# Weight prefetch across the r/k/v input projections, scheduling of the RWKV front stage, and tail PSUM alternation

A Trainium2 kernel in Tile, reviewed for correctness before it was run.

## The reference

~~~python
import math
import jax, jax.numpy as jnp
from jax import lax
import numpy as np
D_MODEL = 1024
BATCH = 1
SEQ = 1024
DEPTH = 1
RWKV_WIDTH = D_MODEL // 2
RWKV_HEAD = 64
RWKV_HEADS = RWKV_WIDTH // RWKV_HEAD
DECAY_RANK = 64
AAA_RANK = 64
GATE_RANK = 128
RWKV_SPLITS = (RWKV_WIDTH, 2 * RWKV_WIDTH, 3 * RWKV_WIDTH,
               3 * RWKV_WIDTH + DECAY_RANK, 3 * RWKV_WIDTH + DECAY_RANK + AAA_RANK)
N_RWKV_COLS = 3 * RWKV_WIDTH + DECAY_RANK + AAA_RANK + GATE_RANK
LNX_EPS = 64e-5
S5_WIDTH = D_MODEL // 2
S5_GROUP = 16
S5_GROUPS = S5_WIDTH // S5_GROUP
S5_STATE = 64
STEP_MIN = 1e-3
STEP_MAX = 1e-1
N_IN_COLS = N_RWKV_COLS + S5_WIDTH + 2 * D_MODEL
D_FF = 256 * ((8 * D_MODEL // 3 + 255) // 256)
CONV_WIDTH = 3
NORM_EPS = 1e-6
kernel_name = 'hybrid_rwkv7_s5_gated_merge_convffn'
def rms_norm(x, g):
    xf = x.astype(jnp.float32)
    y = xf * lax.rsqrt(jnp.mean(xf * xf, axis=-1, keepdims=True) + NORM_EPS)
    return y.astype(x.dtype) * g
def token_shift(p, mu):
    prev = jnp.pad(p, ((0, 0), (1, 0), (0, 0)))[:, :-1]
    return p + (prev - p) * mu
def wkv7_scan(r, decay, k, v, a_vec, b_vec):
    bsz, _, nh, n = r.shape
    def step(S, inp):
        r_t, w_t, k_t, v_t, a_t, b_t = inp
        sa = jnp.einsum('bhij,bhj->bhi', S, a_t)
        S = (S * w_t[:, :, None, :] + sa[..., None] * b_t[:, :, None, :]
             + v_t[..., None] * k_t[:, :, None, :])
        return S, jnp.einsum('bhij,bhj->bhi', S, r_t)
    xs = tuple(jnp.moveaxis(t, 1, 0) for t in (r, decay, k, v, a_vec, b_vec))
    S0 = jnp.zeros((bsz, nh, n, n), jnp.float32)
    _, ys = lax.scan(step, S0, xs)
    return jnp.moveaxis(ys, 0, 1)
def rwkv7_branch(p, mu, w0, w2, a0, a2, g2, k_k, k_a, r_k, lnx_w, lnx_b):
    dtype = p.dtype
    f32 = jnp.float32
    bsz, L, _ = p.shape
    p = token_shift(p.astype(f32), mu.astype(f32))
    r, k, v, wd, ad, gd = jnp.split(p, RWKV_SPLITS, axis=-1)
    w = -jax.nn.softplus(-(w0 + jnp.tanh(wd) @ w2)) - 0.5
    decay = jnp.exp(-jnp.exp(w))
    a = jax.nn.sigmoid(a0 + ad @ a2)
    g = jax.nn.sigmoid(gd) @ g2
    hs = (bsz, L, RWKV_HEADS, RWKV_HEAD)
    kk = (k * k_k).reshape(hs)
    kk = kk / jnp.maximum(jnp.linalg.norm(kk, axis=-1, keepdims=True), 1e-12)
    k = k * (1.0 + (a - 1.0) * k_a)
    rh, kh, vh = r.reshape(hs), k.reshape(hs), v.reshape(hs)
    ah = a.reshape(hs)
    y = wkv7_scan(rh, decay.reshape(hs), kh, vh, -kk, kk * ah)
    mean = jnp.mean(y, axis=-1, keepdims=True)
    var = jnp.mean(jnp.square(y - mean), axis=-1, keepdims=True)
    y = ((y - mean) * lax.rsqrt(var + LNX_EPS)).reshape(bsz, L, RWKV_WIDTH) * lnx_w + lnx_b
    bonus = jnp.sum(rh * kh * r_k, axis=-1, keepdims=True) * vh
    y = (y + bonus.reshape(bsz, L, RWKV_WIDTH)) * g
    return y.astype(dtype)
def s5_combine(left, right):
    a_i, b_i = left
    a_j, b_j = right
    return a_j * a_i, a_j * b_i + b_j
def s5_branch(u, a_re, a_im, b_re, b_im, c_re, c_im, d, log_step, w_glu, b_glu):
    f32 = jnp.float32
    bsz, L, _ = u.shape
    lam = lax.complex(a_re.astype(f32), a_im.astype(f32))
    dt = jnp.exp(log_step.astype(f32))[:, None]
    a_bar = jnp.exp(lam * dt)
    b_bar = ((a_bar - 1.0) / lam)[..., None] * lax.complex(b_re.astype(f32), b_im.astype(f32))
    c = lax.complex(c_re.astype(f32), c_im.astype(f32))
    ug = u.astype(f32).reshape(bsz, L, S5_GROUPS, S5_GROUP)
    bu = jnp.einsum('gpc,blgc->blgp', b_bar, ug.astype(jnp.complex64))
    a_elems = jnp.broadcast_to(a_bar, (1, L, S5_GROUPS, S5_STATE))
    _, states = lax.associative_scan(s5_combine, (a_elems, bu), axis=1)
    y = jnp.real(jnp.einsum('gcp,blgp->blgc', c, states)) + d.astype(f32).reshape(S5_GROUPS, S5_GROUP) * ug
    y = jax.nn.gelu(y.reshape(bsz, L, S5_WIDTH)).astype(u.dtype)
    return y * jax.nn.sigmoid(y @ w_glu + b_glu)
def conv_ffn(h, w_up, conv_w, conv_b, w_down):
    L = h.shape[1]
    z = h @ w_up
    zp = jnp.pad(z, ((0, 0), (CONV_WIDTH - 1, 0), (0, 0)))
    z = conv_b + sum(conv_w[j] * zp[:, j:j + L] for j in range(CONV_WIDTH))
    gate, val = jnp.split(z, 2, axis=-1)
    return (jax.nn.gelu(gate) * val) @ w_down
def setup_inputs(seed: int = 0) -> dict:
    key = jax.random.key(seed)
    ks = jax.random.split(key, 40)
    f32 = jnp.float32
    Ld, W, G, P, C, F = DEPTH, RWKV_WIDTH, S5_GROUPS, S5_STATE, S5_GROUP, D_FF
    def nrm(k, shape, scale):
        return jax.random.normal(k, shape, f32) * scale
    def gain(k, shape):
        return 1.0 + 0.05 * jax.random.normal(k, shape, f32)
    n = jnp.arange(P, dtype=f32)
    return {
        'x': nrm(ks[0], (BATCH, SEQ, D_MODEL), 1.0),
        'norm_mix_pre': gain(ks[1], (Ld, D_MODEL)),
        'norm_mix_post': gain(ks[2], (Ld, D_MODEL)),
        'norm_ffn_pre': gain(ks[3], (Ld, D_MODEL)),
        'norm_ffn_post': gain(ks[4], (Ld, D_MODEL)),
        'w_in': nrm(ks[5], (Ld, D_MODEL, N_IN_COLS), D_MODEL ** -0.5),
        'b_gate': nrm(ks[6], (Ld, 2 * D_MODEL), 0.02),
        'rwkv_shift_mu': jax.random.uniform(ks[7], (Ld, N_RWKV_COLS), f32, 0.0, 1.0),
        'rwkv_w0': jax.random.uniform(ks[8], (Ld, W), f32, -6.0, -1.0),
        'rwkv_w2': nrm(ks[9], (Ld, DECAY_RANK, W), 0.1 * DECAY_RANK ** -0.5),
        'rwkv_a0': nrm(ks[10], (Ld, W), 0.1),
        'rwkv_a2': nrm(ks[11], (Ld, AAA_RANK, W), 0.1 * AAA_RANK ** -0.5),
        'rwkv_g2': nrm(ks[12], (Ld, GATE_RANK, W), GATE_RANK ** -0.5),
        'rwkv_k_k': 0.85 + 0.05 * jax.random.normal(ks[13], (Ld, W), f32),
        'rwkv_k_a': gain(ks[14], (Ld, W)),
        'rwkv_r_k': nrm(ks[15], (Ld, RWKV_HEADS, RWKV_HEAD), 0.3),
        'rwkv_lnx_w': gain(ks[16], (Ld, W)),
        'rwkv_lnx_b': nrm(ks[17], (Ld, W), 0.02),
        's5_a_re': -0.5 + 0.01 * jax.random.normal(ks[18], (Ld, G, P), f32),
        's5_a_im': math.pi * n + 0.01 * jax.random.normal(ks[19], (Ld, G, P), f32),
        's5_b_re': nrm(ks[20], (Ld, G, P, C), (2 * C) ** -0.5),
        's5_b_im': nrm(ks[21], (Ld, G, P, C), (2 * C) ** -0.5),
        's5_c_re': nrm(ks[22], (Ld, G, C, P), P ** -0.5),
        's5_c_im': nrm(ks[23], (Ld, G, C, P), P ** -0.5),
        's5_d': nrm(ks[24], (Ld, S5_WIDTH), 1.0),
        's5_log_step': jax.random.uniform(ks[25], (Ld, G), f32, math.log(STEP_MIN), math.log(STEP_MAX)),
        's5_w_glu': nrm(ks[26], (Ld, S5_WIDTH, S5_WIDTH), S5_WIDTH ** -0.5),
        's5_b_glu': nrm(ks[27], (Ld, S5_WIDTH), 0.02),
        'w_branch_rwkv': nrm(ks[28], (Ld, W, D_MODEL), W ** -0.5),
        'w_branch_s5': nrm(ks[29], (Ld, S5_WIDTH, D_MODEL), S5_WIDTH ** -0.5),
        'w_out': nrm(ks[30], (Ld, D_MODEL, D_MODEL), D_MODEL ** -0.5),
        'ffn_w_up': nrm(ks[31], (Ld, D_MODEL, 2 * F), D_MODEL ** -0.5),
        'ffn_conv_w': nrm(ks[32], (Ld, CONV_WIDTH, 2 * F), CONV_WIDTH ** -0.5),
        'ffn_conv_b': nrm(ks[33], (Ld, 2 * F), 0.02),
        'ffn_w_down': nrm(ks[34], (Ld, F, D_MODEL), F ** -0.5),
    }
def reference(x, norm_mix_pre, norm_mix_post, norm_ffn_pre, norm_ffn_post, w_in, b_gate,
              rwkv_shift_mu, rwkv_w0, rwkv_w2, rwkv_a0, rwkv_a2, rwkv_g2, rwkv_k_k, rwkv_k_a,
              rwkv_r_k, rwkv_lnx_w, rwkv_lnx_b, s5_a_re, s5_a_im, s5_b_re, s5_b_im, s5_c_re,
              s5_c_im, s5_d, s5_log_step, s5_w_glu, s5_b_glu, w_branch_rwkv, w_branch_s5, w_out,
              ffn_w_up, ffn_conv_w, ffn_conv_b, ffn_w_down):
    for l in range(DEPTH):
        h = rms_norm(x, norm_mix_pre[l])
        proj = h @ w_in[l]
        p_rwkv = proj[..., :N_RWKV_COLS]
        u_s5 = proj[..., N_RWKV_COLS:N_RWKV_COLS + S5_WIDTH]
        gates = jax.nn.sigmoid(proj[..., N_RWKV_COLS + S5_WIDTH:] + b_gate[l])
        g_rwkv, g_s5 = jnp.split(gates, 2, axis=-1)
        o_rwkv = rwkv7_branch(p_rwkv, rwkv_shift_mu[l], rwkv_w0[l], rwkv_w2[l], rwkv_a0[l],
                              rwkv_a2[l], rwkv_g2[l], rwkv_k_k[l], rwkv_k_a[l], rwkv_r_k[l],
                              rwkv_lnx_w[l], rwkv_lnx_b[l]) @ w_branch_rwkv[l]
        o_s5 = s5_branch(u_s5, s5_a_re[l], s5_a_im[l], s5_b_re[l], s5_b_im[l], s5_c_re[l],
                         s5_c_im[l], s5_d[l], s5_log_step[l], s5_w_glu[l], s5_b_glu[l]) @ w_branch_s5[l]
        mixed = (g_rwkv * o_rwkv + g_s5 * o_s5) @ w_out[l]
        x = x + rms_norm(mixed, norm_mix_post[l])
        h = rms_norm(x, norm_ffn_pre[l])
        f = conv_ffn(h, ffn_w_up[l], ffn_conv_w[l], ffn_conv_b[l], ffn_w_down[l])
        x = x + rms_norm(f, norm_ffn_post[l])
    return x
_drawn_inputs = setup_inputs
def setup_inputs(seed=0):
    import zlib
    import numpy as np
    out = dict(_drawn_inputs(seed))
    spreads = {}
    factors = {'b_gate': 8.0,
     'rwkv_w2': 8.0,
     'rwkv_lnx_b': 4.523,
     's5_a_re': 200.0,
     's5_b_glu': 8.0,
     'ffn_conv_b': 3.498,
     's5_a_im': 34.624,
     's5_b_re': 47.568,
     's5_b_im': 47.296,
     's5_c_re': 47.68,
     's5_c_im': 47.44,
     's5_log_step': 37.888}
    for name, (base, spread) in spreads.items():
        noise = np.random.default_rng([zlib.crc32(name.encode()), seed]).standard_normal(out[name].shape)
        drawn = base * np.exp(spread * noise) if base else spread * noise
        out[name] = __import__('jax').numpy.asarray(drawn.astype(out[name].dtype))
    for name, factor in factors.items():
        out[name] = (out[name] * factor).astype(out[name].dtype)
    return out
~~~

## The kernel before

This version passed the check below.

Parts that the change does not touch are left out, as marked.

~~~python
import math
from contextlib import ExitStack
import numpy as np
import concourse.bass as bass
import concourse.tile as tile
from concourse import mybir
F32 = mybir.dt.float32
F32R = mybir.dt.float32r
I32 = mybir.dt.int32
AF = mybir.ActivationFunctionType
ALU = mybir.AluOpType
AX = mybir.AxisListType
PSUM = bass.MemoryType.PSUM
DRAM = bass.MemoryType.DRAM
D = 1024
T = 1024
NK = D // 128
NH = 8
HD = 64
FT = 22
CDEC = math.exp(-0.5)
MAGIC = 1.5 * 2.0 ** 23
TWO_PI = 2.0 * math.pi
HS = (slice(0, 64), slice(64, 128))
SIN_SCALE = 6.2831845
VEC = {}
# ... lines 27 to 33 left out
NVEC = _o
CST = {}
# ... lines 36 to 40 left out
NCST = _o
# ... lines 42 to 60 left out
class Kern:
    def __init__(self, tc, a, out, dbg=None):
        self.tc, self.nc, self.a, self.out = tc, tc.nc, a, out
        self.dbg = dbg or {}
        self.n = 0
        tc.cur_priority += 1000000
# ... lines 67 to 72 left out
    def t4(self, shape):
        return self.s5p.tile(list(shape), F32, tag="T4", name=self.nm("t4"), bufs=NT4)
    def t2(self, dt=F32, shape=(128, 512)):
        return self.work.tile(list(shape), dt, tag="T2", name=self.nm("t2"))
    def ev(self, shape=(128, 512)):
        return self.evp.tile(list(shape), F32, tag="ev", name=self.nm("ev"))
    def mmp(self):
        return self.ps.tile([128, 1024], F32, tag="mm", name=self.nm("mm"), bufs=2)
    def gmp(self):
        if self.tail:
            self.flip = not self.flip
            return self.mmp()[:, 0:512] if self.flip else self.chp()
        return self.ps.tile([128, 512], F32, tag="gm", name=self.nm("gm"), bufs=self.ngm)
    def rp(self, shape=(128, 512)):
        return self.ps.tile(list(shape), F32, tag="rp", name=self.nm("rp"), bufs=2)
    def chp(self, par=None):
        tag = "ch" if par is None else f"ch{par}"
        return self.ps.tile([128, 512], F32, tag=tag, name=self.nm("ch"), bufs=2)
    def chk(self, bufs=2):
        return self.psx.tile([128, 1024], F32, tag="chk", name=self.nm("chk"), bufs=bufs)
    def chb(self):
        return self.psx.tile([128, 512], F32, tag="chb", name=self.nm("chb"), bufs=2)
# ... lines 95 to 100 left out
    def rsqrt(self, x, n, tag):
        nc = self.nc
        V = nc.vector
        y = self.small.tile([128, n], F32, tag=tag + "y", name=self.nm("rsy"), bufs=2)
        h = self.small.tile([128, n], F32, tag=tag + "h", name=self.nm("rsh"), bufs=2)
# ... lines 106 to 113 left out
    def load_w(self, *srcs):
        nc = self.nc
        wh, wl = [], []
        with self.tc.high_priority(HPW):
            for src in srcs:
                for o in range(0, src.shape[1], 512):
                    n = min(512, src.shape[1] - o)
                    h = self.wp.tile([128, 512], F32R, tag="wh", name=self.nm("wh"), bufs=NWH)
                    l = self.wp.tile([128, 512], F32R, tag="wl", name=self.nm("wl"), bufs=NWL)
                    f = self.wp.tile([128, 512], F32, tag="wf", name=self.nm("wf"), bufs=NWF)
                    nc.sync.dma_start(f[:, :n], src[:, o:o + n])
                    nc.scalar.copy(h[:, :n], f[:, :n])
                    nc.vector.tensor_tensor(l[:, :n], f[:, :n], h[:, :n].bitcast(F32), ALU.subtract)
                    wh.append(h)
                    wl.append(l)
        return wh, wl
    def mm3_steps(self, ps, w, wk, xh, xl, ks=None, first=True, last=True):
        wh, wl = w
        ks = list(ks or range(len(xh)))
        for k in ks:
            j = wk + k
# ... lines 135 to 143 left out
    def skewed(self, tiles, xs, ks, late):
# ... lines 145 to 147 left out
        for p, (w, _) in zip(ps, tiles):
            yield from self.mm3_steps(p, w, 0, xh, xl, ks[:-late], last=False)
        for p, (w, use) in zip(ps, tiles):
            yield from self.mm3_steps(p, w, 0, xh, xl, ks[-late:], first=False)
            use(p)
    def mm3(self, *args):
        for _ in self.mm3_steps(*args):
            pass
    def drive(self, lanes):
        lanes = [[prio, gen, 0.0] for prio, gen in lanes]
        while lanes:
            for lane in lanes:
                prio, gen, ready = lane
                if self.fill and not self.pause and self.credit < 0:
                    continue
                if ready() if callable(ready) else ready <= self.now:
# ... lines 164 to 172 left out
            else:
                if not self.background():
                    t = [x[2] for x in lanes if not callable(x[2])]
                    assert t, "no lane can run"
                    self.now = min(t)
    def background(self):
        while self.fill and not self.pause:
            with self.tc.high_priority(self.fill_prio):
                c = next(self.fill[0], None)
            if c is not None:
                self.now += c
                self.credit = min(self.credit + c, CREDIT)
# ... lines 185 to 187 left out
    def drain(self, done=None):
        while not (done and done()) and self.background():
            pass
    def split(self, hi, lo, x, eng=None):
        self.nc.scalar.copy(hi, x)
        (eng or self.nc.vector).tensor_tensor(lo, x, hi.bitcast(F32), ALU.subtract)
    def split_half(self, hi, lo, x, eng=None):
        self.nc.scalar.mul(hi, x, 0.5)
        self.nc.vector.scalar_tensor_tensor(lo, x, 0.5, hi.bitcast(F32), ALU.mult, ALU.subtract)
    def hsplit(self, x, k, hp, half=False, eng=None):
        hi = hp.tile([128, 512], F32R, tag=f"hh{k}", name=self.nm("hh"), bufs=1)
        lo = hp.tile([128, 512], F32R, tag=f"hl{k}", name=self.nm("hl"), bufs=1)
        (self.split_half if half else self.split)(hi, lo, x, eng or self.nc.vector)
        return hi, lo
    def sumsq(self, ss, sq, first):
# ... lines 203 to 205 left out
    def tm(self):
        return self.nrt.tile([128, 512], F32, tag="Tm", name=self.nm("tm"), bufs=NTM)
    def tx(self):
        return self.nrm.tile([128, 512], F32, tag="Tx", name=self.nm("tx"), bufs=NTX)
    def square_into(self, acc, x):
        sq = self.tm()
        self.nc.scalar.activation(sq, x, AF.Square)
        if acc is not None:
            self.nc.vector.tensor_tensor(sq, sq, acc, ALU.add)
        return sq
    def rstd(self, ss, eps, scale):
        v = self.small.tile([128, 4], F32, tag="rv", name=self.nm("rv"), bufs=2)
# ... lines 218 to 223 left out
    def setup(self):
        nc = self.nc
        self.vecs = self.const.tile([128, NVEC], F32, name="vecs")
        self.csts = self.const.tile([128, NCST], F32, name="csts")
        nc.gpsimd.dma_start(self.csts[:, 0:128], self.a["cst"][:, 0:128])
        nc.gpsimd.dma_start(self.vecs, self.a["vec"])
        self.ones1 = self.const.tile([128, 1], F32, name="ones1")
        nc.gpsimd.memset(self.ones1, 1.0)
        self.last = self.const.tile([128, 14], F32, name="last")
        self.edge = self.const.tile([128, 4 * FT], F32, name="edge")
        self.hpi = self.const.tile([128, 1], F32, name="hpi")
        nc.gpsimd.memset(self.hpi, math.pi / 2)
        o, n = VEC["mu"]
        self.mu1 = self.const.tile([128, n], F32, name="mu1")
        nc.vector.tensor_scalar(self.mu1, self.vecs[:, o:o + n], -1.0, 1.0, ALU.mult, ALU.add)
        self.hb = {}
        for name in ("b_gate", "w0", "a0", "b_glu"):
            o, n = VEC[name]
            t = self.const.tile([128, n], F32, name="hb_" + name)
# ... lines 243 to 245 left out
        self.ka_h = self.const.tile([128, n], F32, name="ka_h")
        self.ka_1 = self.const.tile([128, n], F32, name="ka_1")
        nc.vector.tensor_scalar(self.ka_h, self.vecs[:, o:o + n], 0.5, None, ALU.mult)
        nc.vector.tensor_scalar(self.ka_1, self.vecs[:, o:o + n], -0.5, 1.0, ALU.mult, ALU.add)
    def s5_setup(self):
# ... lines 251 to 254 left out
        with self.tc.tile_pool(reuse_waits="tile", name="s5tmp", bufs=1) as pool:
            def sm(n=32, dt=F32):
                return pool.tile([128, n], dt, name=self.nm("sm"))
# ... lines 258 to 318 left out
            PI_ = 3.1415925
# ... lines 320 to 351 left out
            s["fh"] = c.tile([128, 32], F32, name="s5fh")
            s["fl"] = c.tile([128, 32], F32, name="s5fl")
# ... lines 354 to 361 left out
            def halves(top, bot, name):
                y = c.tile([128, 32], F32, name=name)
# ... lines 364 to 372 left out
            s["rho"] = c.tile([128, 32], F32, name="s5rho")
            V.tensor_tensor(s["rho"], r4, r4, ALU.mult)
            ar = c.tile([128, 9, 32], F32, name="s5ar")
            ai = c.tile([128, 9, 32], F32, name="s5ai")
# ... lines 377 to 380 left out
            for w in (1, 2, 4):
# ... lines 382 to 384 left out
                t1 = pool.tile([128, w, 32], F32, name=self.nm("pw"))
                t2 = pool.tile([128, w, 32], F32, name=self.nm("pw"))
# ... lines 387 to 389 left out
                t1 = pool.tile([128, w, 32], F32, name=self.nm("pw"))
                t2 = pool.tile([128, w, 32], F32, name=self.nm("pw"))
# ... lines 392 to 395 left out
            q1 = c.tile([128, 9, 32], F32, name="s5q1")
            q2 = c.tile([128, 9, 32], F32, name="s5q2")
# ... lines 398 to 402 left out
            s["d"] = c.tile([16, 32], F32, name="s5d")
            nc.sync.dma_start(s["d"], a["s5_d"])
    def s5_load(self, b):
        g8 = slice(b * 8, b * 8 + 8)
        self.s5w[b] = []
        for n, j in (("s5_b", 0), ("s5_b", 1), ("s5_c", 0), ("s5_c", 1)):
            t = self.s5c.tile([128, 8, 16], F32, tag=f"{n}{j}", name=self.nm(n), bufs=2)
            self.nc.sync.dma_start(t, self.a[n][j, :, g8, :])
            self.s5w[b].append(t)
    def s5_tables(self, b, d):
# ... lines 413 to 419 left out
        def small():
            return self.s5p.tile([128, 8, 16], F32, tag="sml", bufs=6, name=self.nm("sml"))
# ... lines 422 to 436 left out
        ca = self.s5p.tile([128, 8, 9, 16], F32, tag="ca", name=self.nm("ca"), bufs=2)
        ct = self.s5p.tile([128, 8, 9, 16], F32, tag="ct", name=self.nm("ct"))
        cb = self.s5p.tile([128, 8, 9, 16], F32, tag="cb", name=self.nm("cb"), bufs=2)
# ... lines 440 to 445 left out
        ct2 = self.s5p.tile([128, 8, 9, 16], F32, tag="ct", name=self.nm("ct"))
# ... lines 447 to 450 left out
        wT = self.s5p.tile([128, 8, 3, 64], F32, tag="wT", name=self.nm("wT"))
# ... lines 452 to 457 left out
        kpad = self.s5p.tile([16, 8, 15, 16], F32, tag="kpad", name=self.nm("kpad"))
        G.memset(kpad[:, :, 0:7, :], 0.0)
        ps = self.chk().rearrange("p (g n) -> p g n", n=128)
        for g in range(8):
            mm(ps[0:16, g], bb[:, g, :], ca[:, g, 0:8, :], start=g % 4 == 0, stop=True, skip_group_check=True)
        A.copy(kpad[:, :, 7:15, :], ps[0:16].rearrange("p g (j c) -> p g j c", c=16))
        dg = self.s5p.tile([16, 8, 16], F32, tag="dg", name=self.nm("dg"))
        o, _ = CST["ident"]
# ... lines 466 to 487 left out
    def s5_batch(self, b, d, ys):
# ... lines 489 to 514 left out
        for g in range(8):
            mm(ps[:, g], toep[:, g], u8[:, g, :], start=g % 4 == 0, stop=False, skip_group_check=True)
            mm(ps[:, g], ca[:, g, 1:9, :], z[:, g, :], start=False, stop=False, skip_group_check=True)
            mm(ps[:, g], cb[:, g, 1:9, :], rot[:, g, :], start=False, stop=True, skip_group_check=True)
        A.copy(y8, ps)
        for th in range(2):
            A.dma_start(ys[th].rearrange("c g j n -> j c g n"), y8[:, :, th * 64:th * 64 + 64])
        yield 5.4, 0
    def rwkv_setup(self):
        nc = self.nc
        self.S = [self.rk.tile([128, 2, 64], F32, name=f"S{g}") for g in range(2)]
        for g in range(2):
            nc.gpsimd.memset(self.S[g], 0.0)
    def tg(self, tag, bufs, shape=(128, 512), dt=F32, pool=None):
        return (pool or self.rk).tile(list(shape), dt, tag=tag, name=self.nm(tag), bufs=bufs)
    def rwkv_tiles(self, d, g, th):
# ... lines 531 to 537 left out
        d["md"] = self.dram.tile([2, 2, 16, 32, 32], F32, tag="md", name=self.nm("md"), bufs=3)
        d["bv"] = self.dram.tile([2, 128, 512], F32, tag="bv", name=self.nm("bv"), bufs=3)
    def rwkv_front(self, d, u):
# ... lines 541 to 553 left out
            return t
        k, tz, ta, r = (ld(x) for x in (self.RKV[4 + p], self.TZ[p], self.TA[p], self.RKV[p]))
        self.squared = A.activation(kk, k, AF.Square, scale=self.vec("k_k", p))
        yield 0, T_LD
        yield 0, lambda: not self.leveling
        st = self.rp((128, 4, 2))
        for tb in range(4):
            mm(st[:, tb], kk[:, tb * 128:(tb + 1) * 128], self.cst("ones_bd")[:, 0:128:64], start=tb == 0, stop=True,
               skip_group_check=True)
        sv = self.small.tile([128, 8], F32, tag="sv", name=self.nm("sv"), bufs=2)
# ... lines 564 to 566 left out
        if self.levelled is not None:
            self.tc.add_manual_dep(scan.ins, self.levelled.ins.name, ORDER)
# ... lines 569 to 574 left out
        V.tensor_tensor(tk, tk, k, ALU.mult)
        for h, sl in enumerate(HS):
            V.tensor_tensor(ar1[h], c64(r)[sl], pe[sl, :, 1:65], ALU.mult)
            V.tensor_tensor(bk1[h], c64(tk)[sl], c64(tz)[sl], ALU.mult)
        yield 0.9, T_KN, 1.5
        kb = self.rp()
        A.copy(c64(yb), y.unsqueeze(2).to_broadcast([128, 8, 64]))
        for tb in range(4):
            nc.tensor.transpose(kb[:, tb * 128:(tb + 1) * 128], yb[:, tb * 128:(tb + 1) * 128], self.cst("ident"))
        V.scalar_tensor_tensor(kk, k, self.vec("k_k", p), kb, ALU.mult, ALU.mult)
        for h, sl in enumerate(HS):
            V.scalar_tensor_tensor(ar0[h], c64(kk)[sl], -1.0, pe[sl, :, 0:64], ALU.mult, ALU.mult)
        V.scalar_tensor_tensor(kk, ta, 1.0, kk, ALU.add, ALU.mult)
        for h, sl in enumerate(HS):
            V.scalar_tensor_tensor(bk0[h], c64(kk)[sl], 0.5, c64(tz)[sl], ALU.mult, ALU.mult)
        v = ld(self.RKV[8 + p], G)
        yield 0.5, T_BK
        gm = [self.cst("gmask")[:, x].unsqueeze(1).to_broadcast([128, 4, 128]) for x in (slice(0, 128), slice(64, 192))]
        for q in range(2):
            yield 0, lambda: self.now >= self.masked
            self.masked = self.now + 1.8 + T_GR
            ps = [self.rp((128, 4, 128)) for h in range(2)]
# ... lines 597 to 614 left out
    def rwkv_nat(self, d):
# ... lines 616 to 621 left out
        for u in range(2):
            v = d["v"][u]
            for q in range(2):
                ps = self.rp((128, 4, 128))
                for c in range(4):
                    nc.tensor.transpose(ps[:, c], d["bk"][:, u, 4 * q + c], ident)
                A.copy(d["bkn"][:, u, 4 * q:4 * q + 4], ps)
                yield 0.5, 0
                ps = self.rp((128, 4, 128))
# ... lines 631 to 637 left out
                for h in range(2):
                    A.copy(d["UV"][HS[1 - h], 4 * q:4 * q + 4, h, u], ps[HS[1 - h], :, HS[h]])
                yield 0.5, 0.8
    def rwkv_inv(self, d):
        nc, V, A = self.nc, self.nc.vector, self.nc.scalar
        mt = self.tg("mt", 1, (128, 2, 1024), pool=self.rka)
        x = self.tg("x", 1, (128, 2, 8, 32), pool=self.rka)
        for rr in range(4):
            nc.gpsimd.dma_start(mt[32 * rr:32 * rr + 32], d["md"].rearrange("u b c q t -> (b c) u (q t)"))
        A.copy(x, self.cst("xinit").rearrange("p (s t) -> p s t", t=32).unsqueeze(1).to_broadcast([128, 2, 8, 32]))
        mt = mt.rearrange("p u (q t) -> p u q t", t=32)
        for q in range(31):
            ns, m = q // 4 + 1, 31 - q
            tm = self.tg("tm", 1, (128, 256), pool=self.rka)
            tv = tm[:, :2 * ns * m].rearrange("p (u s t) -> p u s t", t=m, u=2)
            V.tensor_tensor(tv, x[:, :, 0:ns, q:q + 1].to_broadcast([128, 2, ns, m]),
                            mt[:, :, q:q + 1, q + 1:32].to_broadcast([128, 2, ns, m]), ALU.mult)
            V.tensor_tensor(x[:, :, 0:ns, q + 1:32], x[:, :, 0:ns, q + 1:32], tv, ALU.add)
        xds = self.dram.tile([32, 2, 8, 4, 32], F32, tag="xd", name=self.nm("xd"), bufs=2)
# ... lines 657 to 665 left out
    def rwkv_level(self, d):
        A, V = self.nc.scalar, self.nc.vector
# ... lines 668 to 691 left out
    def rwkv_chain(self, d):
# ... lines 693 to 704 left out
        def keep(pg):
            t = self.small.tile([128, 2, 64], F32, tag="p1", name=self.nm("p1"), bufs=2)
            A.copy(t, pg)
            return t
        _, pg, _ = banks()
# ... lines 710 to 713 left out
        for c in range(8):
# ... lines 715 to 726 left out
            spt = self.small.tile([128, 2, 64], F32, tag="spt", name=self.nm("spt"), bufs=1)
# ... lines 728 to 734 left out
            V.tensor_copy(UV[0:64, c, 0], pu[0:64])
            A.copy(UV[64:128, (c + 1) % 8, 1], pu[64:128])
            yield 0.45, T_CH
            for u, h, sl, ot in uh:
                mm(py[ot, u], gr[:, u, c, h, ot], UV[:, (c + h) % 8, h, u], start=False, **kw)
            o = 64 * (c % 2)
            for h in range(2):
                A.copy(d["yn"][o:o + 64, c // 2, :, h], py[HS[1 - h]])
            for u, h, sl, ot in uh:
                mm(psn[sl, u], bkn[:, u, c, sl], UV[:, (c + h) % 8, h, u], start=False, **kw)
# ... lines 745 to 754 left out
    def rwkv_out(self, d):
# ... lines 756 to 770 left out
        mean = self.small.tile([128, 16], F32, tag="lm", name=self.nm("lm"), bufs=2)
# ... lines 772 to 774 left out
        var = self.small.tile([128, 16], F32, tag="lv", name=self.nm("lv"), bufs=2)
# ... lines 776 to 779 left out
        V.tensor_scalar(var, var, 1.0 / 64, 64e-5, ALU.mult, ALU.add)
        y = self.rsqrt(var, 16, "or")
        V.tensor_tensor(yn, yn, y.unsqueeze(2).to_broadcast([128, 16, 64]), ALU.mult)
        yield 0, T_LF if final else T_LN
# ... lines 784 to 798 left out
            else:
                nc.sync.dma_start(self.YR[p][:, o], y1)
            yield 0.5, 0
    def inproj(self, *jobs, between=None):
        ws = [self.load_w(self.a["w_in"][mt]) for mt, _ in jobs]
        for th in (1, 0) if between else (0, 1):
            for w, (_, use) in zip(ws, jobs):
                ps = self.gmp()
                yield from self.mm3_steps(ps, w, 0, [h[0] for h in self.h[th]], [h[1] for h in self.h[th]])
                use(th, ps)
            if between and th:
                between()
    def load_x(self, th, pool):
        xs = []
        for k in range(NK):
            x = pool.tile([128, 512], F32, name=self.nm("x"), tag="x", bufs=16)
# ... lines 815 to 817 left out
    def norm(self, th, xs, pool):
        nc = self.nc
        ss = self.chk()[:, 0:512]
        for k in range(0, NK, 2):
            sq = [pool.tile([128, 512], F32, tag="sq", name=self.nm("sq"), bufs=8) for _ in range(2)]
# ... lines 823 to 836 left out
    def shifted(self, ps, mt, th):
        V = self.nc.vector
        y = self.ev()
        mu = self.vec("mu", mt)
        self.nc.scalar.activation(y, ps, AF.Identity, scale=self.mu1[:, mt:mt + 1])
        V.scalar_tensor_tensor(y[:, 1:512], ps[:, 0:511], mu, y[:, 1:512], ALU.mult, ALU.add)
        if th == 0:
            V.tensor_copy(self.last[:, mt:mt + 1], ps[:, 511:512])
        else:
            V.scalar_tensor_tensor(y[:, 0:1], self.last[:, mt:mt + 1], mu, y[:, 0:1], ALU.mult, ALU.add)
        return y
    def shifted_into(self, xs, mt):
        nc = self.nc
        def use(th, ps):
            y = self.shifted(ps, mt, th)
            if mt == 12:
                nc.scalar.activation(y[0:64], y[0:64], AF.Tanh)
            else:
# ... lines 855 to 857 left out
            self.split(*xs[-1], y)
        return use
    def lowrank(self, xs, js):
        nc = self.nc
        for j, hb, dst in js:
            w = self.load_w(self.a["w_lr"][j])
            for th in range(2):
                for p in range(4):
# ... lines 866 to 868 left out
                    if hb is None:
                        nc.scalar.copy(t, ps)
                    else:
                        nc.scalar.activation(t, ps, AF.Tanh, bias=self.hb[hb][:, p:p + 1], scale=0.5)
                    if dst is self.TZ:
                        nc.gpsimd.tensor_scalar(t, t, 1.0, 1.0, ALU.add, ALU.mult)
                    nc.gpsimd.dma_start(dst[p][:, th * 512:th * 512 + 512], t)
    def rkv(self, p):
        for mt in (4 + p, p, 8 + p):
            def use(th, ps):
                y = self.shifted(ps, mt, th)
                self.nc.gpsimd.dma_start(self.RKV[mt][:, th * 512:th * 512 + 512], y)
            yield from self.inproj((mt, use))
    def mix_in(self):
        def mixed(a, b, n):
            for i, c in enumerate(a):
                yield c
                if i % n == n - 1:
                    c = next(b, None)
                    if c is not None:
                        yield c
            yield from b
        self.load_u8(self.stored)
        xs = [[], []]
        yield from self.inproj((12, self.shifted_into(xs[0], 12)))
        yield from mixed(self.rkv(0), self.lowrank(xs[0], ((0, "w0", self.TZ), (1, "a0", self.TA))), 3)
        yield from self.inproj((13, self.shifted_into(xs[1], 13)))
        yield from mixed(self.rkv(1), self.lowrank(xs[1], ((2, None, self.TG),)), 4)
        self.mixed_in = True
        for p in (2, 3):
            yield from self.rkv(p)
    def gate_tiles(self, *ms):
        def use(m, th, ps):
            t = self.ev()
            self.nc.scalar.activation(t, ps, AF.Tanh, bias=self.hb["b_gate"][:, m:m + 1], scale=0.5)
            self.nc.gpsimd.dma_start(self.GT[m][:, th * 512:th * 512 + 512], t)
        yield from self.inproj(*((18 + m, lambda th, ps, m=m: use(m, th, ps)) for m in ms),
                               between=self.merge_values if 15 in ms else None)
    def load_u8(self, b):
        self.nc.sync.dma_start(self.u8[b], self.US[b].rearrange("i c g n -> (i c) g n"))
        self.s5_in_done = b
    def s5_in(self, bs, th, ws):
        xh, xl = [h[0] for h in self.h[th]], [h[1] for h in self.h[th]]
        ps = [self.gmp() for _ in bs]
        for _ in zip(*(self.mm3_steps(p, w, 0, xh, xl) for p, w in zip(ps, ws))):
            yield 1.36
        for b, p in zip(bs, ps):
            y = self.ev((128, 8, 64))
            self.nc.scalar.copy(y.rearrange("p i n -> p n i"), p.rearrange("p (n j) -> p n j", j=8)[:, :, ::-1])
            self.nc.sync.dma_start(self.US[b].rearrange("i c g n -> (c g) i n")[:, :, th * 64:th * 64 + 64], y)
    def s5_ws(self, bs):
        return [self.load_w(self.a["w_in"][14 + b]) for b in bs]
    def start(self, xp):
        tc = self.tc
# ... lines 923 to 930 left out
        with tc.high_priority(HPW):
            ws = [self.s5_ws((2, 3))]
        go(norms[0], 6)
        with tc.high_priority(HPW):
# ... lines 935 to 938 left out
        with tc.high_priority(HP):
# ... lines 940 to 942 left out
            self.s5_load(1)
        a = self.s5_in((2, 3), 0, ws[0])
        go(a, 8)
        with tc.high_priority(HPW):
            ws.append(self.s5_ws((0, 1)))
        go(a)
        b = self.s5_in((0, 1), 0, ws[1])
        go(b)
        for _ in range(4):
# ... lines 952 to 956 left out
        go(b, 3)
        c = self.s5_in((0, 1), 1, ws[1])
        go(c, 9)
        for b in range(2):
# ... lines 961 to 966 left out
    def pair(self, where, k):
        hp = self.hp[where]
        return tuple(hp.tile([128, 512], F32R, tag=f"{n}{k}", name=self.nm(n), bufs=1) for n in ("hh", "hl"))
    def lx(self):
        return self.lxp.tile([128, 512], F32R, tag="lx", name=self.nm("lx"))
    def s5_y(self, t, b, th):
        self.nc.gpsimd.dma_start(t, self.YU[b][th].rearrange("c g j n -> (c g) j n"))
        y = self.nc.scalar.activation(t, t, AF.Gelu_apprx_tanh)
        if self.squared is not None:
            self.tc.add_manual_dep(y.ins, self.squared.ins.name, ORDER)
        return t.rearrange("p j n -> p n j")
    def s5_split(self, hi, lo, y):
        r = [x.rearrange("p (n j) -> p n j", j=8) for x in (hi, lo)]
        self.nc.scalar.copy(r[0], y)
        self.nc.vector.tensor_tensor(r[1], y, r[0].bitcast(F32), ALU.subtract)
    def glu_tile(self, m, xs, t, y, to, ahead=False):
        nc = self.nc
        w = self.load_w(self.a["w_glu"][m])
        if ahead:
            y = lambda v=y(): v
        ps = self.gmp()
        yield from self.mm3_steps(ps, w, 0, [x[0] for x in xs], [x[1] for x in xs])
# ... lines 989 to 1008 left out
    def merge_values(self):
        if not self.xs0:
            for b in range(4):
                y = self.hp[1].tile([128, 8, 64], F32, tag=f"hh{b}", name=self.nm("y"), bufs=1)
# ... lines 1013 to 1022 left out
    def merge(self, mg):
# ... lines 1024 to 1029 left out
        for i in range(NK + MGAP):
            if i < NK:
                first.append(self.hp[0].tile([128, 512], F32, tag=f"h{'lh'[i // 4]}{i % 4}", name=self.nm("hl"), bufs=1))
# ... lines 1033 to 1040 left out
    def et(self, shape=(128, 512)):
        return self.early.tile(list(shape), F32, tag="et", name=self.nm("et"), bufs=NET)
    def slots(self, n, k):
        return [self.early.tile([128, 512], F32R, tag=f"{n}{2 * k + i}", name=self.nm("e"), bufs=1) for i in range(2)]
# ... lines 1045 to 1064 left out
    def merge_s5(self, first):
        while self.glu:
            yield from self.glu.pop(0)
        for m in range(NK):
# ... lines 1069 to 1073 left out
            first.append(self.early.tile([128, 512], F32, tag=f"ex{m}", name=self.nm("e"), bufs=1))
# ... lines 1075 to 1121 left out
    def outproj_end(self, th, m, mx, ps):
        nc, hp = self.nc, self.hp[th]
        y = hp.tile([128, 512], F32, tag=f"hl{m}", name=self.nm("mx"), bufs=1)
        nc.scalar.copy(y, ps)
        mx.append(y)
        sq = hp.tile([128, 512], F32, tag=f"hh{m}", name=self.nm("sq"), bufs=1)
# ... lines 1128 to 1136 left out
    def mid_norms(self, th, mx):
# ... lines 1138 to 1158 left out
        for k in KORD:
            if th:
                y = self.y1[k] = self.y1p.tile([128, 512], F32, tag=f"y1{k}", name=self.nm("y1"), bufs=1)
# ... lines 1162 to 1168 left out
    def prep_t(self):
        V, q = self.nc.vector, self.nc.sync
        def keep(n, j, x):
            hi, lo = [self.topp.tile([128, 512], F32R, tag=f"{c}{n}{j}", name=self.nm("t"), bufs=1) for c in "hl"]
# ... lines 1173 to 1232 left out
    def upt(self, tag, dt=F32, bufs=1):
        return self.up[tag].tile([128, 1024], dt, tag=tag, name=self.nm(tag), bufs=bufs)
    def fast_weights(self, i, a1):
        nc, V, hp = self.nc, self.nc.vector, self.hp[1]
        L, R = slice(0, 512), slice(512, 1024)
# ... lines 1238 to 1253 left out
        s4 = [hp.tile([128, 512], F32R, tag=f"h{c}3", name=self.nm("w"), bufs=1) for c in "hl"]
# ... lines 1255 to 1264 left out
    def fast_up(self, begun):
# ... lines 1266 to 1268 left out
        def keep(n, i, ps):
            t = self.hp[1].tile([128, 512], F32, tag=f"h{'hl'[i % 2]}{n}", name=self.nm("p"), bufs=1)
# ... lines 1271 to 1329 left out
    def down(self, dq0, dqf, dqt, dqa, dqs, dqb):
        nc, V, A = self.nc, self.nc.vector, self.nc.scalar
        mm = nc.tensor.matmul
        HF = FT // 2
        groups = DGROUPS
        ng = len(groups)
        def wide(pool, tag, dt=F32, bufs=1):
            return pool.tile([128, 1024], dt, tag=tag, name=self.nm(tag), bufs=bufs)
        def cache(tag, g):
            n = len(groups[g])
            pool = {"A": dq0 if g < 4 else dqt, "T": dqt, "S": dqa, "B": dqa if g < 3 else dqb}[tag]
            return pool.tile([128, 512 * n], F32, tag=f"{tag}{g}", name=self.nm(tag), bufs=1)
# ... lines 1342 to 1406 left out
        def bank(m):
            return self.ps.tile([128, 512], F32, tag=f"d{m}", name=self.nm("d"), bufs=1)
        def product(prep, ps, first, evict, between=lambda g: None):
            for g in range(ng):
                op = prep(g)
# ... lines 1412 to 1420 left out
        def ft(tag):
            return dqf.tile([128, 512], F32, tag=tag, name=self.nm(tag), bufs=1)
        def squares(th, x):
            sq = dqa.tile([128, 512], F32, tag="sq", name=self.nm("sq"), bufs=4)
            A.activation(sq, x, AF.Square)
            if acc[th] is not None:
                add(sq, sq, acc[th])
            acc[th] = sq
# ... lines 1429 to 1446 left out
        def keep1(m):
            f[0][m] = ft(f"p{m}")
            A.copy(f[0][m], b[m])
        def c11(m):
            add(f[0][m], f[0][m], x[m])
            squares(0, f[0][m])
        def keep2(m):
            f[1][m] = ft(f"q{m}")
            A.copy(f[1][m], b[m])
        def c22(m):
            y = f[1][4 + m] = ft(f"r{m}")
            A.copy(y, b[m])
            add(y, y, x[m])
        def c21(m):
            y = f[0][4 + m] = ft(f"s{m}")
            A.copy(y, b[m])
            squares(0, y)
            squares(1, f[1][4 + m])
# ... lines 1465 to 1472 left out
        def middle(g):
# ... lines 1474 to 1478 left out
            elif g == 1:
                bc = bank(1)
                self.spread(bc, d["y"])
                d["bc"] = dq0.tile([128, 512], F32, tag="bc", name=self.nm("bc"), bufs=1)
                A.copy(d["bc"], bc)
            elif g == 3:
                outputs(0, f[0], d["bc"], d["xs"])
# ... lines 1486 to 1488 left out
        product(p2, x, True, c11)
        product(p5, x, True, lambda m: None)
        product(p6, b, False, keep2)
        product(p7, b, False, c22)
# ... lines 1493 to 1501 left out
    def build(self):
        tc, nc = self.tc, self.nc
        with tc.tile_pool(reuse_waits="tile", name="const", bufs=1) as self.const, tc.tile_pool(reuse_waits="tile", name="small", bufs=1) as self.small, \
                tc.tile_pool(name="dram", bufs=1, space=DRAM) as self.dram:
            def dr(n, shape=(128, T)):
                return self.dram.tile(list(shape), F32, name=n)
# ... lines 1508 to 1515 left out
            self.H0 = [dr(f"H0{k}", (128, 512)) for k in range(NK)]
            self.ACT = [dr(f"ACT{i}") for i in range(FT)]
            self.AH = [dr(f"AH{i}", (128, 512)) for i in range(FT)]
            self.tail = self.flip = False
            psum = dict(bufs=1, space=PSUM)
            with tc.manual_schedule(engines={mybir.EngineType.PE}), \
                    tc.tile_pool(reuse_waits="tile", name="pad", bufs=1, side="right") as pad:
                self.nc.gpsimd.memset(pad.tile([128, 40], F32, name="pad"), 0.0)
                with tc.tile_pool(reuse_waits="tile", name="hp0", bufs=1, side="right") as hp0, \
                        tc.tile_pool(reuse_waits="tile", name="hp1", bufs=1, side="right") as hp1, ExitStack() as tops:
                    self.hp = (hp0, hp1)
                    with ExitStack() as low:
                        self.wp = low.enter_context(tc.tile_pool(reuse_waits="tile", name="wp", bufs=1))
                        self.front_half()
                        self.tail = True
                        self.ps = tops.enter_context(tc.tile_pool(reuse_waits="tile", name="psd", **psum))
                        self.y1p = low.enter_context(tc.tile_pool(reuse_waits="tile", name="y1p", bufs=1))
                        self.nrt = low.enter_context(tc.tile_pool(reuse_waits="tile", name="nrt", bufs=1))
                        self.nrm = low.enter_context(tc.tile_pool(reuse_waits="tile", name="nrm", bufs=1))
                        mx = []
                        with tc.tile_pool(reuse_waits="tile", name="work2", bufs=NT2B) as self.work:
                            self.mix_out(mx)
                        self.early_stack.close()
                        self.topp = tops.enter_context(tc.tile_pool(reuse_waits="tile", name="topp", bufs=1, side="right"))
                        self.work = low.enter_context(tc.tile_pool(reuse_waits="tile", name="work3", bufs=NT2C))
# ... lines 1541 to 1547 left out
                        for i in (NFIRST, NFIRST + 1):
                            wh, wl = self.load_w(self.a["w_up"][i])
                            begun[i] = self.begin(i, {n + 1: ((wh[n], wl[n]), 0) for n in range(2)})
                    with tc.tile_pool(reuse_waits="tile", name="upz", bufs=1) as upz, tc.tile_pool(reuse_waits="tile", name="ups", bufs=1) as ups, \
                            tc.tile_pool(reuse_waits="tile", name="upr", bufs=1) as upr, tc.tile_pool(reuse_waits="tile", name="upy", bufs=1) as upy:
# ... lines 1553 to 1555 left out
                with ExitStack() as st:
                    def pool(n, **k):
                        return st.enter_context(tc.tile_pool(reuse_waits="tile", name=n, bufs=1, **k))
# ... lines 1559 to 1570 left out
    def front_half(self):
# ... lines 1572 to 1576 left out
        self.opened, self.outs, self.br0, self.xs0, self.kept, self.y0, self.merged, self.levelled = False, 0, [], [], [], None, False, None
        self.squared = None
        self.s5_in_done, self.stored, self.mixed_in, self.open = -1, None, False, 0
        with tc.tile_pool(reuse_waits="tile", name="lxp", bufs=4) as self.lxp, tc.tile_pool(reuse_waits="tile", name="s5c", bufs=1) as self.s5c, \
                tc.tile_pool(reuse_waits="tile", name="u8p", bufs=1) as u8p, tc.tile_pool(reuse_waits="tile", name="eva", bufs=NEVA) as self.evp, \
                tc.tile_pool(reuse_waits="tile", name="psx", bufs=1, space=PSUM) as self.psx:
            self.ps, self.ngm = self.psx, 4
            self.u8 = [u8p.tile([128, 8, 128], F32, name=f"u8_{b}") for b in range(4)]
            with tc.tile_pool(reuse_waits="tile", name="xp", bufs=1) as xp:
# ... lines 1586 to 1588 left out
            with tc.tile_pool(reuse_waits="tile", name="s5p", bufs=1) as self.s5p:
                self.s5d = [{} for _ in range(4)]
                self.tabs = self.s5_done = -1
                self.drive([(HP, self.s5_lane()), (HP, self.tab_lane())])
                self.drain(lambda: self.mixed_in and not self.open)
        self.early_stack = ExitStack()
        self.rka = self.early_stack.enter_context(tc.tile_pool(reuse_waits="tile", name="rka", bufs=1, side="right"))
        with tc.tile_pool(reuse_waits="tile", name="rk", bufs=1) as self.rk, tc.tile_pool(reuse_waits="tile", name="evb", bufs=NEV) as self.evp, \
                tc.tile_pool(reuse_waits="tile", name="psy", bufs=1, space=PSUM) as self.psx:
# ... lines 1598 to 1600 left out
            self.nat = self.prep = -1
            self.leveling, self.masked = False, 0.0
            self.fronts = 0
            mg, self.mx0 = [], []
            self.drive([(HP2, self.chain_lane(mg)), (HP, self.prep_lane(0)), (HP, self.prep_lane(1)),
                        (0, self.glu_lane())])
            self.drain(lambda: self.mark)
    def s5_lane(self):
        for b in range(4):
            yield 0, lambda: self.s5_in_done >= b and self.tabs >= b
            yield from self.s5_batch(b, self.s5d[b], self.YU[b])
            self.s5_done = b
# ... lines 1613 to 1635 left out
    def chain_lane(self, mg):
        out = None
        for i, d in enumerate(self.ds):
# ... lines 1639 to 1647 left out
            if i == 3:
                self.early_stack.close()
                self.early = self.early_stack.enter_context(self.tc.tile_pool(reuse_waits="tile", name="early", bufs=1, side="right"))
# ... lines 1651 to 1666 left out
T_LD, T_LT = 14.0, 3.0
NEVA = 4
T_KN, T_BK, T_GR, T_INV, T_LV, T_CH, T_LN, T_LF = 17.0, 13.0, 2.5, 62.0, 1.0, 0.8, 16.0, 14.5
T_X, T_GLU = 3.0, 25.0
T_N0, T_RS, T_N1, T_N2, T_N4, T_N5, T_N3 = 2.5, 4.0, 2.2, 5.0, 1.6, 24.0, 2.0
NET = 5
T_PN = 8.0
KORD = (0, 4, 1, 5, 2, 6, 3, 7)
MGAP = 3
PACE, CREDIT = 0.8, 2.0
NLD = 10
NWH = 4
NWL = 4
NWF = 2
NEV = 3
NFIRST = 1
DGROUPS = ((0, 1), (2, 3), (10,), (4, 5), (6, 7), (8, 9))
OUTORD = ((0, 1, 2, 3, 4, 5, 6, 7), (4, 5, 6, 7, 0, 1, 2, 3))
NT2C = 7
NSET = 3
NSB = 2
NT4 = 8
NG = 12
ADDV = (1, 3, 5, 7)
ACCV = (1, 3, 5, 6, 7)
MIDP = 150
HPW, HPN = 400000, 500000
ORDER = mybir.DependencyInfo(mybir.DependencyClass.NoSync, mybir.DependencyReason.SCHED_ONLY)
HP, HP2 = 100000, 200000
NT2B = 15
NTX = 6
NTM = 4
_INS = ("x", "w_in", "vec", "cst", "w_lr", "w_glu", "w_br", "w_out", "w_up", "w_down",
# ... lines 1700 to 1733 left out
def kernel(**inputs):
# ... lines 1735 to 1739 left out
    for name in _INS:
        a = np.ascontiguousarray(lay[name])
        arrays[f"in_{name}_dram"] = a
        args[name] = nc.dram_tensor(f"in_{name}_dram", a.shape, mybir.dt.from_np(a.dtype), kind="ExternalInput").ap()
    out = nc.dram_tensor("out_0_dram", (D, T), F32, kind="ExternalOutput").ap()
# ... lines 1745 to 1749 left out
~~~

## The change

The r/k/v projections now load the next projection's split weights before the current projection's matmuls are issued, so that TensorE does not wait on weight DMA and splitting between column tiles. Column groups 2 and 3 run as one `rkv(2, 3)` sequence, so the prefetch also carries across their boundary. The front stage no longer waits for the levelling stage, and its first Square is ordered on ScalarE behind the latest weight copy. The tail's alternation between the two PSUM tags starts on the other one.

~~~diff
--- before.py
+++ after.py
@@ -121,9 +121,9 @@
                     h = self.wp.tile([128, 512], F32R, tag="wh", name=self.nm("wh"), bufs=NWH)
                     l = self.wp.tile([128, 512], F32R, tag="wl", name=self.nm("wl"), bufs=NWL)
                     f = self.wp.tile([128, 512], F32, tag="wf", name=self.nm("wf"), bufs=NWF)
                     nc.sync.dma_start(f[:, :n], src[:, o:o + n])
-                    nc.scalar.copy(h[:, :n], f[:, :n])
+                    self.last_wh = nc.scalar.copy(h[:, :n], f[:, :n])
                     nc.vector.tensor_tensor(l[:, :n], f[:, :n], h[:, :n].bitcast(F32), ALU.subtract)
                     wh.append(h)
                     wl.append(l)
         return wh, wl
@@ -553,10 +553,11 @@
             q.dma_start(t, src[:, o])
             return t
         k, tz, ta, r = (ld(x) for x in (self.RKV[4 + p], self.TZ[p], self.TA[p], self.RKV[p]))
         self.squared = A.activation(kk, k, AF.Square, scale=self.vec("k_k", p))
+        if d["g"] == d["th"] == 0:
+            self.tc.add_manual_dep(self.squared.ins, self.last_wh.ins.name, ORDER)
         yield 0, T_LD
-        yield 0, lambda: not self.leveling
         st = self.rp((128, 4, 2))
         for tb in range(4):
             mm(st[:, tb], kk[:, tb * 128:(tb + 1) * 128], self.cst("ones_bd")[:, 0:128:64], start=tb == 0, stop=True,
                skip_group_check=True)
@@ -798,10 +799,10 @@
                 self.kept.append(y1)
             else:
                 nc.sync.dma_start(self.YR[p][:, o], y1)
             yield 0.5, 0
-    def inproj(self, *jobs, between=None):
-        ws = [self.load_w(self.a["w_in"][mt]) for mt, _ in jobs]
+    def inproj(self, *jobs, between=None, ws=None):
+        ws = ws or [self.load_w(self.a["w_in"][mt]) for mt, _ in jobs]
         for th in (1, 0) if between else (0, 1):
             for w, (_, use) in zip(ws, jobs):
                 ps = self.gmp()
                 yield from self.mm3_steps(ps, w, 0, [h[0] for h in self.h[th]], [h[1] for h in self.h[th]])
@@ -872,14 +873,17 @@
                         nc.scalar.activation(t, ps, AF.Tanh, bias=self.hb[hb][:, p:p + 1], scale=0.5)
                     if dst is self.TZ:
                         nc.gpsimd.tensor_scalar(t, t, 1.0, 1.0, ALU.add, ALU.mult)
                     nc.gpsimd.dma_start(dst[p][:, th * 512:th * 512 + 512], t)
-    def rkv(self, p):
-        for mt in (4 + p, p, 8 + p):
+    def rkv(self, *ps):
+        mts = [mt for p in ps for mt in (4 + p, p, 8 + p)]
+        ws = [self.load_w(self.a["w_in"][mts[0]])]
+        for n, mt in enumerate(mts):
+            ws += [self.load_w(self.a["w_in"][m]) for m in mts[n + 1:n + 2]]
             def use(th, ps):
                 y = self.shifted(ps, mt, th)
                 self.nc.gpsimd.dma_start(self.RKV[mt][:, th * 512:th * 512 + 512], y)
-            yield from self.inproj((mt, use))
+            yield from self.inproj((mt, use), ws=[ws[n]])
     def mix_in(self):
         def mixed(a, b, n):
             for i, c in enumerate(a):
                 yield c
@@ -894,10 +898,9 @@
         yield from mixed(self.rkv(0), self.lowrank(xs[0], ((0, "w0", self.TZ), (1, "a0", self.TA))), 3)
         yield from self.inproj((13, self.shifted_into(xs[1], 13)))
         yield from mixed(self.rkv(1), self.lowrank(xs[1], ((2, None, self.TG),)), 4)
         self.mixed_in = True
-        for p in (2, 3):
-            yield from self.rkv(p)
+        yield from self.rkv(2, 3)
     def gate_tiles(self, *ms):
         def use(m, th, ps):
             t = self.ev()
             self.nc.scalar.activation(t, ps, AF.Tanh, bias=self.hb["b_gate"][:, m:m + 1], scale=0.5)
@@ -1515,9 +1518,9 @@
             self.X1 = dr("X1", (D, T))
             self.H0 = [dr(f"H0{k}", (128, 512)) for k in range(NK)]
             self.ACT = [dr(f"ACT{i}") for i in range(FT)]
             self.AH = [dr(f"AH{i}", (128, 512)) for i in range(FT)]
-            self.tail = self.flip = False
+            self.tail, self.flip = False, True
             psum = dict(bufs=1, space=PSUM)
             with tc.manual_schedule(engines={mybir.EngineType.PE}), \
                     tc.tile_pool(reuse_waits="tile", name="pad", bufs=1, side="right") as pad:
                 self.nc.gpsimd.memset(pad.tile([128, 40], F32, name="pad"), 0.0)
~~~

## The check

The check is the build for the chip, then a run in the instruction-level simulator with its race detector on. The run must end, and the outputs must be finite and agree with the reference within bounds. The ways it can end:

A. it passes
B. a data race: two accesses to the same memory (SBUF, PSUM or DRAM) that nothing orders, a PSUM bank conflict among them
C. a semaphore race: a wait that different increments can meet, or an increment or clear that is not ordered with a wait and can change what the wait sees
D. deadlock or hang: instructions wait on each other for ever, whether the build finds the cycle, the simulator stops, or the run times out
E. NaN or inf turns up in an output or on the way
F. wrong values: finite, but they differ from the reference by more than the check allows
G. a read of memory that was never written or still holds another tile's data, or an access out of bounds
H. the build refuses the kernel: no space, an operand or instruction that the hardware rules do not allow, or a check of the builder such as low-precision accumulation
I. the chip stops the program with an error

## The review, before the run

**Weight slots `wh`/`wl` (most risk).** `load_w` cuts its source into 512-column tiles. `w_in[mt]` serves eight 128-column k-chunks, so it is 1024 columns wide and takes two `wh` and two `wl` slots. `w_lr[j]` serves four p-chunks, so it takes one of each. The limits `NWH = 4` and `NWL = 4` are unchanged.

Old `rkv(0)` inside `mixed`:
- The first projection holds 2 slots and `w_lr[0]` makes 3.
- The next projection's load is issued only after every matmul of the first, so any slot it waits for is freed by earlier TensorE work.

New `rkv(0)`:
- `ws = [self.load_w(self.a["w_in"][mts[0]])]` takes 2 slots.
- At n=0, `ws += [self.load_w(...) for m in mts[n + 1:n + 2]]` takes 2 more, before the first matmul step. All 4 are now owned.
- `mixed(..., 3)` lets three steps through, then calls `next(b)`.
- `lowrank` runs `w = self.load_w(self.a["w_lr"][j])`, which asks for a fifth slot, and issues its first matmul step.

The oldest `wh` tile holds k=0..3 of `mts[0]`. `inproj` runs both time halves with the same weights. At about one yield per k, that tile's last reader is around step 12 of 16. The lowrank matmul is issued after step 3.

TensorE is under `tc.manual_schedule(engines={mybir.EngineType.PE})`, so it keeps code order. The cycle is:
- The lowrank matmul waits for `w_lr[0]` to be written.
- That write waits for a `wh` slot.
- The slot waits for the remaining `mts[0]` matmuls.
- Those matmuls stand behind the lowrank matmul on TensorE.

Reordering the loads cannot break it. Tiles of one tag are first written in code order, and the `mts[1]` load precedes the `w_lr[0]` load. Both use the same `high_priority(HPW)`.

Step granularity does not rescue it either. With one yield per time half, the third yield falls inside `mts[1]`, when `mts[1]` and `mts[2]` own all four slots, and the same cycle closes. `rkv(1)` mixed with `lowrank` j=2 has the same count.

**`rkv(2, 3)` alone.** Two projections own 4 slots. The load of n+1 reuses the slots of n−1, whose matmuls are all already issued. Safe by itself.

**`inproj(ws=...)`.** At trip n the list holds at least n+1 entries, so `ws[n]` is in range. `use` reads `mt` late, but the generator consumes it before `mt` advances. Safe.

**`wf`, two slots.** Each is freed after the ScalarE copy and VectorE subtract. It adds no cycle of its own.

**PSUM `gm`, four slots.** One rkv tile and one lowrank tile are open together. Safe.

**Removed `not self.leveling` gate.** The front now takes `st = self.rp(...)`, from two `rp` slots, while levelling may be in progress. The body of `rwkv_level` is not visible. If it keeps an `rp` tile across a yield, this is a second ordering risk. `scan` keeps its order edge to `self.levelled`. This stage is reached only after the mixed projections.

**Manual dependency on `last_wh`.** Both instructions are on ScalarE, and the target was issued earlier. It orders without a semaphore and touches no data. It relies on `d["g"]` and `d["th"]`, whose setting lies in unseen lines.

**`self.flip = True`.** This only swaps which of the `mm` and `ch` tags goes first in the tail. Both have two slots. Little risk.

**Data, layouts, numerics.** Weights, k order, splits and DRAM destinations are unchanged. Tile dependencies still cover RKV writes and reads. No new uninitialised read, race or numeric change was found.

**Least trusted place:** the eager second `load_w` in `rkv` while `lowrank` is interleaved, with four slots per tag.

Chances: A 9%, B 1%, C 1%, D 84%, E 0%, F 1%, G 1%, H 3%, I 0%.

Forecast: D.

## The result

The version deadlocked.

~~~text
DeadlockException: Deadlock detected!
Tile ca_393_1663 (needed by I-1666, InstTensorTensor from kernel.py::441) is waiting for a slot of tag 'ca' of pool 's5p' (bufs=2); all of that tag's slots are held by ca_242_984, ca_325_1326.
Tile cb_395_1665 (needed by I-1670, InstTensorTensor from kernel.py::441) is waiting for a slot of tag 'cb' of pool 's5p' (bufs=2); all of that tag's slots are held by cb_244_986, cb_327_1328.
Tile wh_298_1239 (needed by I-1243, InstTensorCopy from kernel.py::125) is waiting for a slot of tag 'wh' of pool 'wp' (bufs=4); all of that tag's slots are held by wh_285_1205, wh_288_1211, wh_291_1217, wh_294_1223.
Tile wf_343_1416 (needed by I-1417, InstDMACopy from kernel.py::124) is waiting for a slot of tag 'wf' of pool 'wp' (bufs=2); all of that tag's slots are held by wf_300_1241, wf_340_1410.
Tile dg_428_1859 (needed by I-1860, InstTensorTensor from kernel.py::466) is waiting for a slot of tag 'dg' of pool 's5p' (bufs=1); all of that tag's slots are held by dg_362_1528.
Tile ct_396_1669 (needed by I-1671, InstTensorTensor from kernel.py::441) is waiting for a slot of tag 'ct' of pool 's5p' (bufs=1); all of that tag's slots are held by ct_394_1664.
Tile sml_452_1980 (needed by I-1987, InstTensorTensor from kernel.py::426) is waiting for a slot of tag 'sml' of pool 's5p' (bufs=6); all of that tag's slots are held by sml_314_1303, sml_382_1640, sml_383_1641, sml_384_1642, sml_455_1983, sml_456_1984.
Tile kpad_426_1847 (needed by I-1848, InstMemset from kernel.py::459) is waiting for a slot of tag 'kpad' of pool 's5p' (bufs=1); all of that tag's slots are held by kpad_360_1516.
If the tiles on a line above must be live at the same time, raise bufs= for their tag or give some of them another tag.
  line 1748, in kernel: with tile.TileContext(nc) as tc:
~~~

## The repair

A later version passed the same check. Against the failing version:

~~~diff
--- before.py
+++ after.py
@@ -872,19 +872,22 @@
                     else:
                         nc.scalar.activation(t, ps, AF.Tanh, bias=self.hb[hb][:, p:p + 1], scale=0.5)
                     if dst is self.TZ:
                         nc.gpsimd.tensor_scalar(t, t, 1.0, 1.0, ALU.add, ALU.mult)
                     nc.gpsimd.dma_start(dst[p][:, th * 512:th * 512 + 512], t)
     def rkv(self, *ps):
         mts = [mt for p in ps for mt in (4 + p, p, 8 + p)]
         ws = [self.load_w(self.a["w_in"][mts[0]])]
         for n, mt in enumerate(mts):
-            ws += [self.load_w(self.a["w_in"][m]) for m in mts[n + 1:n + 2]]
+            if len(ps) > 1:
+                ws += [self.load_w(self.a["w_in"][m]) for m in mts[n + 1:n + 2]]
+            elif n:
+                ws.append(self.load_w(self.a["w_in"][mt]))
             def use(th, ps):
                 y = self.shifted(ps, mt, th)
                 self.nc.gpsimd.dma_start(self.RKV[mt][:, th * 512:th * 512 + 512], y)
             yield from self.inproj((mt, use), ws=[ws[n]])
     def mix_in(self):
         def mixed(a, b, n):
             for i, c in enumerate(a):
                 yield c
                 if i % n == n - 1:
~~~

## Why

**The lines.** The fault is in `rkv`: `ws += [self.load_w(self.a["w_in"][m]) for m in mts[n + 1:n + 2]]` runs before the current projection's matmuls. `mixed` interleaves the same generator with `lowrank`, which does its own `w = self.load_w(self.a["w_lr"][j])`. All of these loads share the tags `wh` and `wl`, and `NWH = 4`, `NWL = 4`.

**Counting the message.** Each pass of `load_w` names `h`, `l` and `f`. That explains the step of 3 between wh_285, wh_288, wh_291 and wh_294, and the pairing of wh_298 with wf_300. Four consecutive tiles are two projections of two tiles each.

Only name 297 lies between the last holder's triple (294 to 296) and wh_298. That fits the one `ps = self.gmp()` in `inproj`. The second numbers agree:
- The triple at 1223 takes three tiles and three instructions, up to 1228.
- 1229 fits the PSUM tile.
- 1230 to 1238 are nine numbers, which fits three steps of three matmuls, after which `mixed(..., 3)` calls `next(b)`.
- wh_298_1239, wf_300_1241 and I-1243 then fit the `lowrank` load. Its copy is on line 125, the `last_wh` line.

This points at `rkv(0)` with `w_lr[0]`, in the first time half of `mts[0]`. `rkv(1)` is mixed after four steps, not three.

**Code order and the cycle.** The holders come first in code: the two tiles of `mts[0]`, then the two of `mts[1]`. Three `mts[0]` steps follow, then the load into wh_298 (the waiter) and a first `lowrank` step. Only after that come the remaining `mts[0]` steps and all of `mts[1]`.

TensorE keeps that order under `tc.manual_schedule(engines={mybir.EngineType.PE})`. The `lowrank` matmul waits for I-1243 to fill wh_298, and I-1243 waits for a slot. Every slot waits for matmuls that stand behind the `lowrank` matmul.

**The other lines of the message.** wf_300 is loaded, but it cannot be released while I-1243 waits. wf_340 holds the second `wf` slot, so wf_343 cannot start. The `s5p` lines (`ca`, `cb`, `ct`, `dg`, `sml`, `kpad`) fit table work whose readers queue behind the stalled TensorE. The message does not prove that for each one.

**The repair.** With `if len(ps) > 1:` the prefetch remains only for `rkv(2, 3)`, which is not passed through `mixed`. For one group, `elif n:` loads `mt` just before its own `inproj`, as in the version before.
- At the first `lowrank` load, 2 + 1 = 3 slots are owned.
- The next projection's load can reuse `mts[0]` slots, because all matmuls of `mts[0]` are already issued.
- In `rkv(2, 3)`, the load of n+1 reuses the slots of n−1, whose matmuls are likewise issued.

This removes the cycle and does not merely quiet the check. It gives up the prefetch in `rkv(0)` and `rkv(1)`.

**Unrelated lines.** The removed `leveling` gate, the `last_wh` dependency, `self.flip` and the `ws=` argument all remain in the version that passed.

**Not settled.** The bodies of `nm` and `mm3_steps`, and the middle of `lowrank`, are left out, so the numbers fit the account without naming each instruction. Whether `rkv(1)` would also lock is not run. Five slots for both `wh` and `wl` would cover 2 + 2 + 1, but that is not run, and room in SBUF is unknown.

## On a chip

The build refuses the kernel, so no program from this version reaches a chip. The cycle is real: a program carrying these waits would leave TensorE waiting for a weight copy that can never start. The Trainium skill's "Debugging Trainium Hangs" lists an unsatisfiable set of dependencies among the causes of kernel-level hangs; no run on a chip is shown.

## The review in hindsight

The review was right about both the letter and the place. The deciding step was to count slots at the interleaving point instead of inside `rkv` alone: "All 4 are now owned", then `lowrank` "asks for a fifth slot". It then used TensorE's fixed order to show that the slots' last readers stand behind the matmul that needs the fifth.

The tool's numbers agree: four `wh` holders, one further name, nine instruction numbers, then the waiting tile. They also favour its first reading of one yield per k. Only one PSUM name precedes the stalled load, so the alternative of one yield per time half was not needed.

It also separated `rkv(2, 3)`, calling it "Safe by itself", and the repair keeps the prefetch exactly there. The places it marked as secondary, the removed `leveling` gate and the manual dependency, are still in the version that passed. No real flaw in the argument shows.

## What to carry to other kernels

When a load is moved ahead of the work that uses it, recount the slots of its tag over every generator interleaved with that code, not only over the loop that was edited. On an engine held to code order, a new tile must find a free slot, or one whose last reader on that engine stands earlier than the new tile's first reader there. In a message that lists many tags, look first for the waiting tile whose holders are released only by work queued behind it; other lines may be consequences.
